# A change to a kernel

A Trainium2 kernel in Tile. Each change is traced through the code before it is run; then its result is given, and at the end why.

## The inputs

From the reference program:

~~~python
D_MODEL = 1024
BATCH = 1
SEQ = 512
DEPTH = 1
RET_HEADS = 4
RET_QK_DIM = 128
RET_V_DIM = 256
RET_CHUNK = 128
RET_QK_WIDTH = RET_HEADS * RET_QK_DIM
RET_V_WIDTH = RET_HEADS * RET_V_DIM
ROPE_BASE = 10000.0
SGU_GROUPS = 4
SGU_GROUP_DIM = 256
SGU_CHUNK = 128
SGU_WIDTH = SGU_GROUPS * SGU_GROUP_DIM
IN_WIDTHS = (RET_QK_WIDTH, RET_QK_WIDTH, RET_V_WIDTH, RET_V_WIDTH, SGU_WIDTH, SGU_WIDTH, D_MODEL, D_MODEL)
IN_WIDTH = 7168
IN_SPLITS = (512, 1024, 2048, 3072, 4096, 5120, 6144)
PEER_HEADS = 8
PEER_N_KEYS = 128
PEER_N_EXPERTS = PEER_N_KEYS * PEER_N_KEYS
PEER_KEY_DIM = 256
PEER_HALF = PEER_KEY_DIM // 2
PEER_TOPK = 16
PEER_TOKEN_BLOCK = 128
N_MOD = 6
EPS = 1e-6
kernel_name = "hybrid_retention_sgu_peer_block"
_first_inputs = setup_inputs
_narrow_inputs = setup_inputs
~~~

The reference program's inputs, by name, type and shape:

~~~text
x: float32 [1, 512, 1024]
c: float32 [1, 1024]
w_ada: float32 [1, 1024, 6144]
b_ada: float32 [1, 6144]
norm1_g: float32 [1, 1024]
w_in: float32 [1, 1024, 7168]
ret_gn_g: float32 [1, 1024]
sgu_ln_g: float32 [1, 1024]
sgu_ln_b: float32 [1, 1024]
sgu_w: float32 [1, 4, 128, 128]
sgu_b: float32 [1, 4, 128]
w_ret_out: float32 [1, 1024, 1024]
w_sgu_out: float32 [1, 1024, 1024]
w_out: float32 [1, 1024, 1024]
norm2_g: float32 [1, 1024]
peer_w_q: float32 [1, 1024, 2048]
peer_sub_keys: float32 [1, 8, 2, 128, 128]
peer_u: float32 [1, 16384, 1024]
peer_v: float32 [1, 16384, 1024]
final_g: float32 [1024]
~~~

## The kernel

This version passes the check below. Parts that the changes do not touch are left out, as marked.

~~~python
from contextlib import ExitStack
import numpy as np
import concourse.bass as bass
import concourse.tile as tile
from concourse import mybir
from concourse._compat import with_exitstack
from concourse.masks import make_identity
F32 = mybir.dt.float32
F32R = mybir.dt.float32r
F16 = mybir.dt.float16
BF16 = mybir.dt.bfloat16
I32 = mybir.dt.int32
U32 = mybir.dt.uint32
AF = mybir.ActivationFunctionType
OP = mybir.AluOpType
AX = mybir.AxisListType
S, D = 512, 1024
NT = S // 128
ND = D // 128
H = 4
PH = 8
NHP = 2 * PH
K = 16
NA = 3
TP = 128 * NA
HC = 64
TA = TP - HC
EPS = 1e-6
CAND = 16 + 7 * 8 + 8
NEG = -3.0e38
TB = 32
TO = 16
# ... lines 33 to 39 stand in the diff
        self.nc, self.pool, self.units = nc, pool, []
        self.ra, self.sa = 5, 3
        self.nd = self.ns = self.ng = 0
        self.raw, self.hl = {}, {}
        self.plain = set()
    def add(self, ap, prep=None, plain=False):
        self.units.append((ap, prep))
        if plain:
            self.plain.add(len(self.units) - 1)
    def dma(self, upto):
        while self.nd < min(upto, len(self.units)):
            t = self.pool.tile([128, 1024], F32, name="raw", tag="raw", bufs=5)
            self.nc.sync.dma_start(t, self.units[self.nd][0])
            self.raw[self.nd] = t
            self.nd += 1
    def prep(self, k):
        ap, f = self.units[k]
        if f is not None:
            f(self.raw[k])
            self.units[k] = (ap, None)
    def split(self, upto):
        while self.ns < min(upto, len(self.units)):
            k = self.ns
            self.dma(k + 1)
            if k in self.plain:
                self.ns += 1
                continue
            self.prep(k)
            r = self.raw.pop(k)
            h = self.pool.tile([128, 1024], F32R, name="wh", tag="wh", bufs=4)
            l = self.pool.tile([128, 1024], F32R, name="wl", tag="wl", bufs=4)
            self.nc.scalar.copy(h, r)
            if k + 1 in self.raw:
                self.prep(k + 1)
            self.nc.vector.tensor_tensor(l, r, h.bitcast(F32), op=OP.subtract)
            self.hl[k] = (h, l)
            self.ns += 1
    def get(self):
        k = self.ng
        self.ng += 1
        self.dma(k + self.ra)
        self.split(k + self.sa)
        self.split(k + 1)
        return self.raw.pop(k) if k in self.plain else self.hl.pop(k)
def plan():
    steps, bq, dq, pend = [], [], [], []
    t = {"P": 0.0, "V": 0.0, "n": 0, "credit": 0.0, "go": False}
    def ahead():
        while pend and pend[0][0] <= t["P"]:
            _, st, c = pend.pop(0)
            steps.append(st)
            t["P"] += c
        steps.append(("U", t["n"]))
        t["n"] += 1
        t["P"] += 4.35
        if t["go"]:
            t["credit"] += GPU
    def pump():
        while (bq or dq) and t["V"] <= t["P"] + 6.0:
            if t["credit"] >= 1.0:
                t["credit"] -= 1.0
                steps.append(("gather",))
                t["V"] += 1.3
                continue
            st, c, after = (bq or dq).pop(0)
            while len(pend) > 1:
                steps.append(pend[0][1])
# ... lines 107 to 113 stand in the diff
                pend.append((t["V"] + 1.0, after[0], after[1]))
    def score(hp):
        steps.append(("score", hp))
        t["P"] += 0.9
        dq.append((("st1", hp), 3.2, None))
        if hp % 2:
            dq.append((("st2", hp // 2), 3.4, None))
# ... lines 121 to 126 stand in the diff
    ahead()
    for g in range(4):
        for u in range(4):
            if g and u:
                score(4 * (g - 1) + u)
# ... lines 132 to 146 stand in the diff
        dq.append((("list", i, 1), 4.2 if i else 4.8, (("listT", i), 0.8)))
    dq.append((("wstart",), 0.0, None))
    for b in range(TA // TO):
        dq.append((("oh", b), 4.6, (("wmm", b), 1.8)))
    while bq or dq:
        pump()
        if bq or dq:
            ahead()
    while pend:
        ahead()
    for _ in range(t["n"] % 2):
        ahead()
    return steps, t["n"]
@with_exitstack
def block_kernel(ctx: ExitStack, tc: tile.TileContext, a, out, dbg=None):
    nc = tc.nc
    V, A, P, T = nc.vector, nc.scalar, nc.gpsimd, nc.tensor
    def pool(name, bufs=1, side=None, space=None):
        kw = {} if space is None else {"space": space}
        return tc.tile_pool(name=name, bufs=bufs, side=side, reuse_waits="tile", **kw) if space is None \
            else tc.tile_pool(name=name, bufs=bufs, **kw)
    def dump(name, ap, slot=None):
        if dbg is not None and name in dbg:
            nc.sync.dma_start(dbg[name] if slot is None else dbg[name][slot], ap)
    psum = ctx.enter_context(pool("psum", bufs=8, space=bass.MemoryType.PSUM))
    cp = ctx.enter_context(pool("cp"))
    dr = ctx.enter_context(pool("dr", space=bass.MemoryType.DRAM))
    ctx.enter_context(tc.manual_schedule())
# ... lines 175 to 177 left out
    def small(p, shape, dt=F32, tag="sm"):
# ... lines 179 to 181 left out
    def rsqrt(p, dst, src, n, mul, tag):
# ... lines 183 to 185 left out
        A.activation(w, src, AF.Sqrt, scale=mul, bias=epsb)
        V.tensor_scalar(m, src, mul, EPS, op0=OP.mult, op1=OP.add)
        V.reciprocal(r, w)
# ... lines 189 to 193 left out
        V.tensor_scalar(w, w, -0.5, 1.5, op0=OP.mult, op1=OP.add)
        V.tensor_tensor(dst, w, r, op=OP.mult)
    wt = ctx.enter_context(pool("wt"))
    big_p = ctx.enter_context(pool("big"))
    tmp2_cm = pool("tmp2"); tmp2 = tmp2_cm.__enter__()
    tmp_cm = pool("tmp"); tmp = tmp_cm.__enter__()
    def big(shape, dt, name):
        return big_p.tile(shape, dt, name=name, tag="big", bufs=6)
# ... lines 202 to 212 left out
    def ada_dma(k, where=None, eng=None):
        ada_raw[k] = []
        for h in range(2):
            t = where[:, h] if where is not None else tmp.tile([128, 4, 256], F32, name="ada", tag="ada", bufs=4)
            (eng or P).dma_start(t, a["w_ada"][k, h])
            ada_raw[k].append(t)
    def ada_acc(k):
        acc = [tmp.tile([128, 256], F32, name="acc%d" % h, tag="acc", bufs=4) for h in range(2)]
        raw = ada_raw.pop(k)
        for j in range(4):
            for h in range(2):
# ... lines 224 to 226 left out
                else:
                    V.scalar_tensor_tensor(acc[h], raw[h][:, j, :], cT[:, kc:kc + 1], acc[h], op0=OP.mult, op1=OP.add)
        V.tensor_tensor(acc[0], acc[0], acc[1], op=OP.add)
        return acc[0]
    mod = cp.tile([128, 4, 8], F32, name="mod")
    def ada_sum(acc, which, d, gcol):
# ... lines 233 to 236 left out
        V.tensor_tensor(b, ps[:, 0:2], cols[:, gcol + 1:gcol + 3, d], op=OP.add)
        V.tensor_scalar(mod[:, 2 * which + 1, d:d + 1], mod[:, 2 * which + 1, d:d + 1], 1.0, cols[:, gcol, d:d + 1],
                        op0=OP.add, op1=OP.mult)
    gates = cp.tile([128, 2, D], F32, name="gates")
    def gate_sum(acc, which, q):
# ... lines 242 to 244 left out
        V.tensor_tensor(g, ps[:, 0:256], g, op=OP.add)
    GQ, GK, GV, GG, GU, GSV, GA, GB = 0, 1, 2, 4, 6, 8, 10, 12
    ws = Stream(nc, wt)
    def add_group(w, g):
        for u in range(4):
            ws.add(w[g, u])
    def add_two(w, prep=None):
        for u in range(4):
            for g in range(2):
                ws.add(w[g, u], None if prep is None else (lambda r, g=g: prep(r, g)))
# ... lines 255 to 264 left out
    def gate_prep(r, g):
        V.tensor_tensor(r.rearrange("p (a n) -> p a n", a=2), r.rearrange("p (a n) -> p a n", a=2),
                        gates[:, 0:1, g * 512:(g + 1) * 512].to_broadcast([128, 2, 512]), op=OP.mult)
# ... lines 268 to 272 left out
    while ia < NAH or jf < NCH:
        if jf < NCH and (jf < NAH + PRE or (jf - NAH - PRE) * (NAH - 6) < ia * (NCH - NAH - PRE)):
            items.append((jf, True))
            jf += 1
        else:
            items.append((ia, False))
            ia += 1
    for st in steps:
        if st[0] == "U":
            ws.add(a["uT"][st[1]], plain=True)
        elif st[0] == "q":
            ws.add(a["w_q"][st[1], st[2]])
    for i in range(PRE):
        ws.add(a["uT"][items[i][0]])
    for i in range(NCH):
        if PRE <= i + LA < NCH and items[i + LA][1]:
            ws.add(a["uT"][items[i + LA][0]])
        ws.add(a["v"][items[i][0] * 128:(items[i][0] + 1) * 128, :])
    def unit_mm(mode, u, wH, wL, sH, sL, targets, dds=(0, 1)):
        wH = wH.rearrange("p (a n) -> p a n", a=2)
        wL = wL.rearrange("p (a n) -> p a n", a=2)
        for ps, b in targets:
            ab = slice(b * 128, (b + 1) * 128)
# ... lines 296 to 306 left out
    def gemm(mode, sH, sL, evict, hooks=None, tiles=(0, 1, 2, 3)):
        banks = {}
        for u in range(4):
            wH, wL = ws.get()
# ... lines 311 to 317 left out
    xn = big([128, NT, D], F32, "xn")
    stage = [big([128, 2, 2, 4, 256], F32, "stage") for _ in range(3)]
# ... lines 320 to 322 left out
    ws.dma(1)
    ada_dma(1, stage[0][:, 1], nc.sync)
    ws.dma(2)
    for k in range(2, 6):
        ada_dma(k, stage[k // 2][:, k % 2], nc.sync)
        if k < 5:
            ws.dma(k + 1)
# ... lines 330 to 334 left out
    for t in range(NT):
        scr = tmp2.tile([128, D], BF16, name="scr4", tag="t2", bufs=5)
        A.activation(scr, xn[:, t, :], AF.Square, accum_out=ss[:, t:t + 1])
    rsqrt(cp, rs, ss, NT, 1.0 / D, "rq")
# ... lines 339 to 343 left out
    hH = big([128, ND, S], F32R, "hH")
    hL = big([128, ND, S], F32R, "hL")
# ... lines 346 to 353 left out
    def to_hT(d, ps):
        w = tmp2.tile([128, S], F32, name="ht", tag="t2", bufs=5)
        A.activation(w, ps, AF.Identity, bias=mod[:, 0, d:d + 1], scale=mod[:, 1, d:d + 1])
        A.copy(hH[:, d, :], w)
        V.tensor_tensor(hL[:, d, :], w, hH[:, d, :].bitcast(F32), op=OP.subtract)
# ... lines 359 to 363 left out
    def warm_up(n):
        for _ in range(n):
            T.matmul(warm[:, 0:128], ones, ident, start=True, stop=True)
    warm_up(50)
    ws.ra, ws.sa = 0, 0
# ... lines 369 to 383 left out
    ws.split(1)
    st_c(0)
    ws.split(2)
    for d in range(ND):
        st_b(d + 1)
        st_a(d + 2)
        ws.split(d + 3)
        if d == 3:
            ws.dma(10)
        st_c(d + 1)
        if d == 0:
            banks0 = [(bank(), b) for b in range(4)]
            banks1 = [(bank(), b) for b in range(2)]
            ws.dma(6)
            for k in (6, 7):
                ada_dma(k, None, nc.sync)
                ws.dma(k + 1)
        if d % 2 == 0:
            wu = [ws.get(), ws.get()]
        for (wH, wL), bs in zip(wu, (banks0, banks1)):
            unit_mm("nat", d // 2, wH, wL, hH, hL, bs, dds=(d % 2,))
    lnr = big([128, 2, D], F32, "lnr")
    svg = big([128, NT, D], F32, "svg")
    nc.sync.dma_start(lnr[:, 0, :], a["ln_g"].to_broadcast([128, D]))
    nc.sync.dma_start(lnr[:, 1, :], a["ln_b"].to_broadcast([128, D]))
    nc.sync.dma_start(rope, a["rope"])
    nc.sync.dma_start(wsT, a["wsT"])
    nc.sync.dma_start(bsb, a["sgu_b"].to_broadcast([128, 512]).rearrange("p (g t) -> p g t", g=4))
    nc.sync.dma_start(gates[:, 0, :], a["b_ada"][2:3, :].to_broadcast([128, D]))
    nc.sync.dma_start(gates[:, 1, :], a["b_ada"][5:6, :].to_broadcast([128, D]))
    ws.dma(12)
    for g in range(4):
        P.affine_select(wsT[:, g, :], wsT[:, g, :], pattern=[[1, 128]], compare_op=OP.is_ge, fill=0.0,
# ... lines 417 to 419 left out
    ws.ra, ws.sa = 5, 3
# ... lines 421 to 428 left out
    def ada_bg():
        if ada_wait:
# ... lines 431 to 433 left out
            elif k < 20:
# ... lines 435 to 441 left out
        ada_wait.append((k, ada_acc(k)))
# ... lines 443 to 448 left out
    def ln_stats():
        for t in range(NT):
            st = tmp.tile([128, 2, 6], F32, name="st", tag="st", bufs=2)
# ... lines 452 to 455 left out
    def ln_apply(t):
        v = svg[:, t, :]
        V.scalar_tensor_tensor(v, v, mv[:, t, 0:1], lnr[:, 0, :], op0=OP.subtract, op1=OP.mult)
        V.scalar_tensor_tensor(v, v, lrs[:, t:t + 1], lnr[:, 1, :], op0=OP.mult, op1=OP.add)
    qk = big([128, 2, H, S], F32, "qk")
    def ev_rope(w):
        def f(b, ps):
            x = ps.rearrange("p (h d) -> p h d", h=H)
            x1, x2 = x[:, :, 0:64], x[:, :, 64:128]
            cb = rope[:, b, 0:1, :].to_broadcast([128, H, 64])
            sb = rope[:, b, 1:2, :].to_broadcast([128, H, 64])
            r = tmp2.tile([128, H, 128], F32, name="rr", tag="t2", bufs=5)
            u = tmp.tile([128, H, 64], F32, name="ru", tag="ru", bufs=2)
            V.tensor_tensor(r[:, :, 0:64], x1, cb, op=OP.mult)
            V.tensor_tensor(u, x2, sb, op=OP.mult)
            V.tensor_tensor(r[:, :, 0:64], r[:, :, 0:64], u, op=OP.subtract)
            u = tmp.tile([128, H, 64], F32, name="ru", tag="ru", bufs=2)
            V.tensor_tensor(r[:, :, 64:128], x1, sb, op=OP.mult)
            V.tensor_tensor(u, x2, cb, op=OP.mult)
            V.tensor_tensor(r[:, :, 64:128], r[:, :, 64:128], u, op=OP.add)
            pend.append((w, b, r))
        return f
    pend = []
    def rope_tr():
# ... lines 480 to 483 left out
        A.copy(qk[:, w, :, b * 128:(b + 1) * 128], ps.rearrange("p (h t) -> p h t", h=H))
    yH = yL = None
    mixed = {}
    def mix(cc):
# ... lines 488 to 492 left out
        m = tmp2.tile([128, NT, 128], F32, name="mx", tag="t2", bufs=5)
        V.tensor_tensor(m, ps.rearrange("p (n t) -> p n t", n=NT), bsb[:, g:g + 1, :].to_broadcast([128, NT, 128]),
                        op=OP.add)
        mixed[cc] = m
    def split_y(cc):
        m = mixed.pop(cc).rearrange("p n t -> p (n t)")
        A.copy(yH[:, cc, :], m)
        V.tensor_tensor(yL[:, cc, :], m, yH[:, cc, :].bitcast(F32), op=OP.subtract)
    def ev_u(g):
        def f(b, ps):
            cc = 4 * g + b
            u = tmp2.tile([128, S], F32, name="ug", tag="t2", bufs=5)
# ... lines 505 to 515 left out
    yH = big([128, ND, S], F32R, "yH")
    yL = big([128, ND, S], F32R, "yL")
# ... lines 518 to 526 left out
    brb = big([128, ND, S], F32, "brb")
# ... lines 528 to 542 left out
    def dec_load(h):
        dec[h] = tmp.tile([128, S], F32, name="dec", tag="dec", bufs=2)
        P.dma_start(dec[h], a["decay"][h])
    def scores(h):
        p = tmp.tile([128, 1024], F32, name="PT", tag="ada", bufs=4)
        p2 = tmp.tile([128, 256], F32, name="PT2", tag="pt2", bufs=3)
# ... lines 549 to 558 left out
    v = big([128, NT, D], F32, "v")
    def ev_v(g):
        def f(b, ps):
            A.copy(v[:, b, g * 512:(g + 1) * 512], ps)
        return f
    z = big([128, NT, D], F32, "z")
    hmv = cp.tile([128, NT, H, 2], F32, name="hmv")
    hrs = cp.tile([128, NT, H], F32, name="hrs")
    def pv(i, hp):
        ps = bank()
        for hh in range(2):
            h = 2 * hp + hh
# ... lines 571 to 573 left out
        A.copy(z[:, i, hp * 512:(hp + 1) * 512], ps)
        for hh in range(2):
            st = tmp.tile([128, 2, 6], F32, name="st", tag="st", bufs=2)
            V.bn_stats(st[:, 0, :], ps[:, hh * 256:(hh + 1) * 256])
            V.bn_aggr(hmv[:, i, 2 * hp + hh, :], st[:, 0, :])
# ... lines 579 to 581 left out
    def hn_apply(i):
        for h in range(H):
            zz = z[:, i, h * 256:(h + 1) * 256]
            V.tensor_scalar(zz, zz, hmv[:, i, h, 0:1], hrs[:, i, h:h + 1], op0=OP.subtract, op1=OP.mult)
# ... lines 586 to 591 left out
    def ev_g(g):
        def f(b, ps):
            s_ = tmp2.tile([128, 512], F32, name="sg", tag="t2", bufs=5)
# ... lines 595 to 598 left out
    def zT(cc):
# ... lines 600 to 604 left out
        V.scalar_tensor_tensor(zL[:, cc, :], ps, gc, zH[:, cc, :].bitcast(F32), op0=OP.mult, op1=OP.subtract)
# ... lines 606 to 614 left out
    zH = big([128, ND, S], F32R, "zH")
    zL = big([128, ND, S], F32R, "zL")
    sga = None
    def ev_ga(g):
        def f(b, ps):
            nonlocal sga
            if sga is None:
                sga = big([128, ND, S], F32, "sga")
# ... lines 623 to 628 left out
    mH = big([128, ND, S], F32R, "mH")
    mL = big([128, ND, S], F32R, "mL")
    def ev_ret(g):
        def f(b, ps):
            dm = 4 * g + b
            w = tmp2.tile([128, S], F32, name="mg", tag="t2", bufs=5)
            V.tensor_tensor(w, ps, sga[:, dm, :], op=OP.mult)
            V.tensor_tensor(w, w, brb[:, dm, :], op=OP.add)
            A.copy(mH[:, dm, :], w)
            V.tensor_tensor(mL[:, dm, :], w, mH[:, dm, :].bitcast(F32), op=OP.subtract)
# ... lines 639 to 648 left out
    kp = ctx.enter_context(pool("kp", side="right"))
    tk_cm = pool("tk", side="right"); tkp = tk_cm.__enter__()
    x2 = big([128, NT, D], F32, "x2")
    xn2 = big([128, NT, D], F32, "xn2")
    x2d = dr.tile([NT, 128, D], F32, name="x2d")
# ... lines 654 to 657 left out
    bk = [[bank() for _ in range(4)] for _ in range(2)]
    last = []
    for u in range(4):
        for g in range(2):
            if u >= 2:
                ws.sa = 0
            w = ws.get()
            if u < 2:
                unit_mm("nat", u, w[0], w[1], mH, mL, [(bk[g][b], b) for b in range(NT)])
            else:
                last.append((u, g, w))
# ... lines 669 to 671 left out
    def x2_tile(t):
        for g in range(2):
            xx = x2[:, t, g * 512:(g + 1) * 512]
            V.tensor_tensor(xx, bk[g][t], xx, op=OP.add)
        P.dma_start(x2d[t], x2[:, t, :])
        A.activation(xn2[:, t, :], x2[:, t, :], AF.Square, accum_out=ss2[:, t:t + 1])
    def xn2_tile(t):
        rsqrt(kp, rs2[:, t:t + 1], ss2[:, t:t + 1], 1, 1.0 / D, "r2")
        V.tensor_scalar(xn2[:, t, 0:512], x2[:, t, 0:512], rs2[:, t:t + 1], None, op0=OP.mult)
        A.activation(xn2[:, t, 512:1024], x2[:, t, 512:1024], AF.Copy, scale=rs2[:, t:t + 1])
    h2H = big([128, ND, S], F32R, "h2H")
    h2L = big([128, ND, S], F32R, "h2L")
    h2B = kp.tile([128, D], F32, name="h2B")
    h2d = dr.tile([HC, D], F32, name="h2d")
    def h2w(t):
        if t < NA:
            return h2F[:, :, t * 128:(t + 1) * 128]
        return x2[:, t, :].rearrange("p (d t) -> p d t", d=ND)
    def h2_tile(t):
        w = h2w(t)
        pq = []
        for q in range(2):
            ps = bank()
            pq.append(ps)
# ... lines 696 to 698 left out
        for q in range(2):
            for i in range(4):
                d = 4 * q + i
                pi = pq[q][:, i * 128:(i + 1) * 128]
                if q:
                    V.tensor_scalar(w[:, d, :], pi, mod[:, 3, d:d + 1], mod[:, 2, d:d + 1], op0=OP.mult, op1=OP.add)
                else:
                    A.activation(w[:, d, :], pi, AF.Identity, bias=mod[:, 2, d:d + 1], scale=mod[:, 3, d:d + 1])
    def h2_split(t):
        ts = slice(t * 128, (t + 1) * 128)
        w = h2w(t)
        for q in range(2):
            dq = slice(4 * q, 4 * q + 4)
            A.copy(h2H[:, dq, ts], w[:, dq, :])
            V.tensor_tensor(h2L[:, dq, ts], w[:, dq, :], h2H[:, dq, ts].bitcast(F32), op=OP.subtract)
        if t in (0, NA):
            for q in range(2):
# ... lines 716 to 718 left out
                if t:
                    A.copy(h2B[:, q * 512:(q + 1) * 512], ps)
                else:
                    hc = xn2[:HC, 0, q * 512:(q + 1) * 512]
                    A.copy(hc, ps[:HC, :])
# ... lines 724 to 727 left out
    for t in range(NA):
        x2_mm(t + 1)
        if t < NA - 1:
# ... lines 731 to 734 left out
        else:
            ws.split(ws.ng + 1)
            h2_tile(t)
            h2_split(t)
            ws.split(ws.ng + 2)
            x2_tile(t + 1)
            xn2_tile(t + 1)
    ws.sa = 3
    def chain_b():
        h2_tile(NA)
        h2_split(NA)
    sd = dr.tile([NAH // 2, 128, 2, TA], F32, name="sd")
    sp_t = [None]
    def u_mm(parts=((0, TA),)):
        h, l = ws.get()
# ... lines 750 to 752 left out
        for p, q in parts:
            for d in range(ND):
                cs = slice(HC + p, HC + q)
# ... lines 756 to 759 left out
    def ahead(c):
        r = ws.get().rearrange("p (d k) -> p d k", d=ND)
# ... lines 762 to 765 left out
        if c % 2 == 0:
            sp_t[0] = kp.tile([128, 2, TA], F32, name="spl", tag="spl", bufs=2)
# ... lines 768 to 770 left out
    keysT, qp = None, None
    MV = tkp.tile([128, NT, NHP, K], F32, name="MV")
    MI = tkp.tile([128, NT, NHP, K], U32, name="MI")
    CT = tkp.tile([128, NT, PH, K], F32, name="CT")
    CI = tkp.tile([128, NT, PH, K], U32, name="CI")
# ... lines 776 to 787 left out
    def stage1(sets):
        top16([(MV[:, t, hp, :], MI[:, t, hp, :], x, tkp.tile([128, 128], F32, name="wk", tag="wk", bufs=4))
               for t, hp, x in sets])
    def stage2(sets):
        r = []
        for t, h in sets:
            c = tkp.tile([128, CAND], F32, name="cand", tag="cand", bufs=3)
            wk = tkp.tile([128, CAND], F32, name="cwk", tag="cwk", bufs=3)
            s1, s2 = MV[:, t, 2 * h, :], MV[:, t, 2 * h + 1, :]
            V.tensor_scalar(c[:, 0:16], s2, s1[:, 0:1], None, op0=OP.add)
            V.tensor_tensor(c[:, 16:72].rearrange("p (r c) -> p r c", c=8),
                            s1[:, 1:8].rearrange("p (r o) -> p r o", o=1).to_broadcast([128, 7, 8]),
                            s2[:, 0:8].rearrange("p (o c) -> p o c", o=1).to_broadcast([128, 7, 8]), op=OP.add)
            V.tensor_scalar(c[:, 72:CAND], s1[:, 8:16], s2[:, 0:1], None, op0=OP.add)
            r.append((CT[:, t, h, :], CI[:, t, h, :], c, wk))
        top16(r)
    qn, qs, s_a = [0], {}, {}
    def q_unit(g, u):
        nonlocal qbanks
        w = ws.get()
# ... lines 808 to 810 left out
        if u == 3:
            for ps, b in qbanks:
                q = qp[:, (qn[0] % 4) * 512:(qn[0] % 4 + 1) * 512]
                qn[0] += 1
                A.copy(q, ps)
                qs[4 * g + b] = q
    qbanks = None
    def score(hp):
        q = qs.pop(hp)
        ps = bank()
        for t in range(NT):
            T.matmul(ps[:, t * 128:(t + 1) * 128], q[:, t * 128:(t + 1) * 128], keysT[:, hp, :], start=True, stop=True)
        i = hp % 15
        s = (qp[:, 2048 + i * TP:2048 + (i + 1) * TP] if i < 5 else lt[:, (i - 5) * TP:(i - 4) * TP])
        s = s.rearrange("p (t n) -> p t n", t=NA)
        A.copy(s, ps[:, :TP].rearrange("p (t n) -> p t n", t=NA))
        A.copy(s_b[:, hp, :], ps[:, TP:S])
        s_a[hp] = s
    NJ = PH * K
    IN = kp.tile([128, 128], F16, name="IN")
    P.iota(IN, pattern=[[1, 128]], base=0, channel_multiplier=0, allow_small_or_imprecise_dtypes=True)
    E_IDX = kp.tile([128, NJ], U32, name="eidx")
    gB = kp.tile([128, NJ], F32, name="gB")
    HJ = NJ // 2
# ... lines 835 to 838 left out
    def prep(tiles, g, st):
        n = len(tiles)
        t0 = tiles[0]
        w = n * NJ
        ii = qp[:, 0:w].bitcast(I32)
        pf, fi, u = (qp[:, i * st:i * st + w] for i in range(1, 4))
        ib = qp[:, 4 * st:4 * st + w].bitcast(BF16).rearrange("p (h w j) -> p h w j", w=2, j=K)
        sm = qp[:, 5 * st:5 * st + n * PH]
        def v3(x):
            return x.rearrange("p (h j) -> p h j", j=K)
        x = CT[:, t0:t0 + n].rearrange("p t h j -> p (t h) j")
        gv = v3(g)
        A.copy(pf, CI[:, t0:t0 + n].rearrange("p t h j -> p (t h j)"))
        V.tensor_tensor(gv, x, x[:, :, 0:1].to_broadcast([128, n * PH, K]), op=OP.subtract)
        A.activation(g, g, AF.Exp)
        V.tensor_scalar(ii, pf, 8.0, 8.0, op0=OP.max, op1=OP.subtract)
        V.tensor_scalar(ii, ii, 3, None, op0=OP.arith_shift_right)
        V.tensor_copy(fi, ii)
        V.tensor_scalar(u, fi, 1.0, 8.0, op0=OP.min, op1=OP.mult)
        V.scalar_tensor_tensor(pf, fi, -8.0, pf, op0=OP.mult, op1=OP.add)
        V.tensor_reduce(sm, gv, axis=AX.X, op=OP.add)
        V.tensor_tensor(pf, pf, u, op=OP.subtract)
        V.reciprocal(sm, sm)
        V.scalar_tensor_tensor(u, fi, 8.0, pf, op0=OP.is_ge, op1=OP.mult)
        V.tensor_tensor(ib[:, :, 0, :], v3(fi), v3(u), op=OP.add)
        V.tensor_tensor(ib[:, :, 1, :], v3(pf), v3(u), op=OP.subtract)
        V.tensor_tensor(gv, gv, sm.rearrange("p (h o) -> p h o", o=1).to_broadcast([128, n * PH, K]), op=OP.mult)
        return ib.rearrange("p h w j -> p (h w j)")
    def resolve_a(t, ib, lt):
        e = lt[:, 0:2048].bitcast(BF16).rearrange("p (i q) -> p i q", i=K)
        mx = lt[:, 2048:4096].bitcast(BF16)
        A.copy(mx.rearrange("p (i q j) -> p i q j", i=K, j=K),
               MI[:, t].rearrange("p q (i o) -> p i q o", o=1).to_broadcast([128, K, NHP, K]))
        for i in range(K):
            V.tensor_scalar(e[:, i, :], ib, float(i), None, op0=OP.is_equal)
    def resolve_b(lt, k1, k2):
        e = lt[:, 0:2048].bitcast(BF16).rearrange("p (i q) -> p i q", i=K)
        mx = lt[:, 2048:4096].bitcast(BF16)
        ef = e.rearrange("p i q -> p (i q)")
        V.tensor_tensor(ef, ef, mx, op=OP.mult)
        n = 2 * NJ * K // 2
        while n > 2 * NJ:
            V.tensor_tensor(ef[:, 0:n], ef[:, 0:n], ef[:, n:2 * n], op=OP.add)
            n //= 2
        ev = e.rearrange("p i (h w j) -> p i h w j", w=2, j=K)
        for w, dst in ((0, k1), (1, k2)):
            V.tensor_tensor(dst.rearrange("p (h j) -> p h j", h=PH), ev[:, 0, :, w, :], ev[:, 1, :, w, :], op=OP.add)
    gA = ibA = None
    kk = {}
    def soft():
        nonlocal gA, ibA
        gA = qp[:, 2624:2624 + NA * NJ]
        ibA = prep(range(NA), gA, 512)
    def lists(t, part):
        if part == 0:
            resolve_a(t, ibA[:, t * 2 * NJ:(t + 1) * 2 * NJ], lt)
            return
        o = 3072 + (t % 2) * 256
        kk[t] = (qp[:, o:o + 128], qp[:, o + 128:o + 256])
        resolve_b(lt, *kk[t])
        if t == 0:
            kc = lt[:HC, 0:NJ]
            ec = lt[:HC, NJ:2 * NJ].bitcast(U32)
            V.scalar_tensor_tensor(kc, kk[t][0][:HC], 128.0, kk[t][1][:HC], op0=OP.mult, op1=OP.add)
            V.tensor_copy(ec, kc)
            A.copy(EC_IDX[:HC, :], ec[:, :HJ])
            P.dma_start(EC_IDX[HC:, :], ec[:, HJ:])
            A.copy(gC[:HC, :], gA[:HC, 0:HJ])
            P.dma_start(gC[HC:, :], gA[:HC, HJ:NJ])
        dump("k1", kk[t][0], t)
        dump("k2", kk[t][1], t)
        dump("g", gA[:, t * NJ:(t + 1) * NJ], t)
    def lists_t(t):
# ... lines 912 to 915 left out
        n = 128 - f
        ts = slice(t * 128 + f - HC, (t + 1) * 128 - HC)
        o = 3584 + (t % 2) * 256
        gt = qp[:, o:o + 128]
        gh = qp[:, o + 128:o + 192].bitcast(F16)
        gl = qp[:, o + 192:o + 256].bitcast(F16)
        A.activation(gt, ps[:, 256:384], AF.Copy, scale=GSC)
        A.copy(gh, gt)
        P.tensor_tensor(gl, gt, gh, op=OP.subtract)
        def wide(x):
            return x[:, f:128].rearrange("p (t o) -> p t o", o=1).to_broadcast([128, n, 4])
        A.copy(KX[:, ts, :], wide(ps[:, 0:128]))
# ... lines 928 to 947 stand in the diff
    ohA = ohB = None
    def w_setup():
        nonlocal ohB, IX, KX, K2, GX
        ohB = big([128, 8192], F16, "ohB")
        IX = ohB[:, 4096:6144].rearrange("p (a n) -> p a n", a=32)
        KX = ohB[:, 6144:6144 + 4 * TA].rearrange("p (t f) -> p t f", f=4)
        K2 = ohB[:, 7680:7680 + TA]
        GX = kp.tile([128, 2, TA, 4], F16, name="GX")
        P.iota(IX.rearrange("p a (t f) -> p a t f", f=4), pattern=[[4, 32], [0, TO], [1, 4]], base=0,
               channel_multiplier=0, allow_small_or_imprecise_dtypes=True)
    IX = KX = K2 = None
    K2X = {}
    def k2_wide(b):
        if b < TA // TO:
            K2X[b] = wx.tile([128, TO, 128], F16, name="k2x", tag="k2x", bufs=2)
            A.copy(K2X[b], K2[:, b * TO:(b + 1) * TO].rearrange("p (t o) -> p t o", o=1).to_broadcast([128, TO, 128]))
    def onehots(b):
        ts = slice(b * TO, (b + 1) * TO)
        def bc(x):
            return x.rearrange("p (o t) f -> p o (t f)", o=1).to_broadcast([128, 32, TO * 4])
# ... lines 968 to 972 left out
        V.tensor_tensor(Al, bc(KX[:, ts, :]), IX, op=OP.is_equal)
        V.tensor_tensor(B_, K2X.pop(b), IN.rearrange("p (o n) -> p o n", o=1).to_broadcast([128, TO, 128]),
                        op=OP.is_equal)
# ... lines 976 to 978 left out
    def wmm(b):
        B_, Ah, Al = OH.pop(b)
        s, r = divmod(b * TO, TB)
        if r == 0:
            stg[s] = big([128, 128, TB], F32, "stg")
# ... lines 984 to 992 left out
        if r + TO == TB:
            P.dma_start(wd[:, :, s].rearrange("q k f t -> k q f t"), stg.pop(s).rearrange("p (q f) t -> p q f t", f=4))
    wx = None
    dots = kp.tile([128, NJ], F32, name="dots")
    dotC = kp.tile([128, HJ], F32, name="dotC")
    NGT = 2 * NJ + 2 * HJ
    def seg(i):
        if i < 2 * NJ:
            return ("u", "v")[i // NJ], i % NJ, E_IDX, (h2B, dots, gB, accB, NJ)
        i -= 2 * NJ
        return ("u", "v")[i // HJ], i % HJ, EC_IDX, (h2C, dotC, gC, accC, HJ)
    accB = accC = h2C = None
# ... lines 1005 to 1014 stand in the diff
                             in_offset=bass.IndirectOffsetOnAxis(ap=ix[:, j:j + 1], axis=0))
        gt_t[i] = r
    def consume():
        i = ng[1]
        ng[1] += 1
        r = gt_t.pop(i)
        tab, j, _, (hx, dt, gx, acc, nj) = seg(i)
        if tab == "u":
            V.scalar_tensor_tensor(r, r, 1.0, hx, op0=OP.mult, op1=OP.mult, accum_out=dt[:, j:j + 1])
            if j == nj - 1:
                A.activation(dt, dt, AF.Gelu)
                V.tensor_tensor(dt, dt, gx, op=OP.mult)
        else:
            V.scalar_tensor_tensor(acc, r, dt[:, j:j + 1], acc, op0=OP.mult, op1=OP.add)
    for st in steps:
        k = st[0]
        if k == "U":
            ahead(st[1])
        elif k == "chainB":
            chain_b()
            keysT = big([128, 2 * NHP, 128], F32, "keysT")
            P.dma_start(keysT[:, :NHP, :], a["keysT"])
# ... lines 1037 to 1043 stand in the diff
            score(st[1])
        elif k == "st1":
            s = s_a.pop(st[1])
            stage1([(t, st[1], s[:, t, :]) for t in range(NA)])
        elif k == "st2":
            stage2([(t, st[1]) for t in range(NA)])
        elif k == "soft":
            soft()
# ... lines 1052 to 1057 stand in the diff
        elif k == "bst2":
# ... lines 1059 to 1068 stand in the diff
            tk_cm.__exit__(None, None, None)
# ... lines 1070 to 1082 stand in the diff
    dump("h2B", h2B)
# ... lines 1084 to 1093 stand in the diff
    h2C = mn.tile([128, D], F32, name="h2C")
    for f in (0, HC):
        nc.sync.dma_start(h2C[f:f + HC, :], h2d)
    gr = [big([128, 4, D], F32, "gr") for _ in range(2)]
    NG = 8
    wq_t, s_t, gs_t, at = {}, {}, {}, {}
    nw = {False: 0, True: 0}
    def w_load(q):
        wq_t[q] = wq_r[q[0]][:, nw[q[0]] % 2]
        nw[q[0]] += 1
        nc.sync.dma_start(wq_t[q], wd[q[1]])
    def s_load(pr):
        s_t[pr] = kp.tile([128, 2, TA], F32, name="sp2", tag="spl", bufs=2)
        nc.sync.dma_start(s_t[pr], sd[pr])
    def a_make(c, isfull, between=None):
        g = gs_t.pop(c) if isfull else s_t[c // 2][:, c % 2, :]
        w = mn.tile([128, TA], F32, name="aw", tag="aw", bufs=2)
        hl = mn.tile([128, 2 * TA + HC], F32R, name="ah", tag="ah", bufs=4)
# ... lines 1112 to 1114 left out
        A.copy(h, w)
        A.copy(hl[:, TA:TA + HC], w[:, 0:HC])
        if between is not None:
            between()
        V.tensor_tensor(l, w, h.bitcast(F32), op=OP.subtract)
        at[c] = hl
    accs = None
    def v_mm(i, tiles, vhl, hl, halves=(0, 1)):
        vh, vl = vhl
        st, sp = (i == 0), (i == NCH - 1)
        for t in tiles:
            if t == 0:
                x = hl[:, TA:TA + 128]
                runs = ((x, vh, st, False), (x, vl, False, sp))
            else:
                o = HC + (t - 1) * 128
                h, l = hl[:, o:o + 128], hl[:, TA + HC + o:TA + HC + o + 128]
                runs = ((h, vh, st, False), (h, vl, False, False), (l, vh, False, sp))
# ... lines 1133 to 1139 stand in the diff
    def gathers(n):
        cap[0] = min(cap[0] + RAMP, NG - 1)
        while ng[0] < min(NGT, ng[1] + int(cap[0])):
            gather()
        for _ in range(n):
            if ng[1] < NGT:
                consume()
                gather()
    gring = [gr[i // 4][:, i % 4, :] for i in range(NG)]
    loads = []
    seen = set()
    for i, (c, f) in enumerate(items):
        for key, fn in (() if f else ((("s", c // 2), lambda c=c: s_load(c // 2)),)) + \
                ((("w", f, c // 4), lambda c=c, f=f: w_load((f, c // 4))),):
            if key not in seen:
                seen.add(key)
                loads.append((i, fn))
    lp = [0]
    def load_upto(i):
        while lp[0] < len(loads) and loads[lp[0]][0] <= i:
            loads[lp[0]][1]()
            lp[0] += 1
    def do_u(i):
        if i < NCH and items[i][1]:
            ps = u_mm()
            g = mn.tile([128, TA], F32, name="gs", tag="gs", bufs=PRE)
            A.activation(g, ps[:, :TA], AF.Gelu)
            gs_t[items[i][0]] = g
    x3 = fo = None
    ss3 = mn.tile([128, NT], F32, name="ss3")
    ss4 = mn.tile([128, 1], F32, name="ss4")
    rs3 = mn.tile([128, NT], F32, name="rs3")
    def fin_load():
        nonlocal x3, fo
        x3 = big([128, NT, D], F32, "x3")
        fo = big([128, NT, D], F32, "fo")
# ... lines 1176 to 1183 stand in the diff
        nonlocal part
        part = gr[1][:, 0:2, :]
        P.dma_start(part[:HC, 1, :], accC[HC:, :])
    def half_a():
        for e in range(2):
            A.copy(part[:, 0, HV[e]], accs[e])
        nc.sync.dma_start(part[HC:, 1, :], part[:HC, 0, :])
        A.copy(part[:HC, 0, :], accC[:HC, :])
    def half_res():
        V.tensor_tensor(part[:, 0, :], part[:, 0, :], part[:, 1, :], op=OP.add)
        V.tensor_tensor(part[:, 0, :], part[:, 0, :], gates[:, 1, :], op=OP.mult)
        V.tensor_tensor(x3[:, 0, :], x3[:, 0, :], part[:, 0, :], op=OP.add)
# ... lines 1196 to 1202 stand in the diff
            V.tensor_tensor(x3[:, t, HV[e]], x3[:, t, HV[e]], w[e], op=OP.add)
        sq(t, slice(0, D), ss3[:, t:t + 1])
        V.tensor_tensor(fo[:, t, :], x3[:, t, :], fo[:, NA, :], op=OP.mult)
    def fin(t):
        rsqrt(mn, rs3[:, t:t + 1], ss3[:, t:t + 1], 1, 1.0 / D, "r3")
# ... lines 1208 to 1214 stand in the diff
    def fin_half(t):
        for e in range(2):
            V.tensor_tensor(fo[:, t, HV[e]], x3[:, t, HV[e]], fo[:, NA, HV[e]], op=OP.mult)
        V.tensor_tensor(ss4, ss4, ss3[:, t:t + 1], op=OP.add)
        rsqrt(mn, rs3[:, t:t + 1], ss4, 1, 1.0 / D, "r3")
        ts = slice(t * 128, (t + 1) * 128)
        V.tensor_scalar(fo[:, t, HV[0]], fo[:, t, HV[0]], rs3[:, t:t + 1], None, op0=OP.mult)
        A.activation(fo[:, t, HV[1]], fo[:, t, HV[1]], AF.Copy, scale=rs3[:, t:t + 1])
        for e in range(2):
            nc.sync.dma_start(out[ts, HV[e]], fo[:, t, HV[e]])
    def fin_b(k):
        x, w = x3[:, NA, :] if k else None, fo[:, 0, :] if k else None
        if k == 0:
            fin_load()
        elif k == 3:
            A.activation(dummy, ones[:, 0:1], AF.Sqrt)
            P.tensor_tensor(w, accB, gates[:, 1, :], op=OP.mult)
            P.tensor_tensor(x, x, w, op=OP.add)
        elif k == 5:
            sq(NA, slice(0, D), ss3[:, NA:NT])
        elif k == 6:
            rsqrt(mn, rs3[:, NA:NT], ss3[:, NA:NT], 1, 1.0 / D, "r3")
        elif k == 7:
            A.activation(x, x, AF.Copy, scale=rs3[:, NA:NT])
            P.tensor_tensor(x, x, fo[:, NA, :], op=OP.mult)
            P.dma_start(out[NA * 128:, :], x)
    for i in range(PRE):
# ... lines 1242 to 1249 left out
    left = NGT - ng[1]
    cost = [1 + (PRE <= i + LA and items[i + LA][1]) for i in range(NCH - LAST)]
    per = left / (sum(cost) - 4)
    since = 0
    assert not any(f for _, f in items[-LAST - LA:])
    for i in range(NCH - LAST):
        if i == NCH - LAST - 1:
            ws.sa = 4
        if i + LA >= PRE:
            do_u(i + LA)
        v_mm(i, range(NA), ws.get(), at.pop(items[i][0]))
# ... lines 1261 to 1268 left out
    for i in range(NCH - LAST, NCH):
        fin_l.append((i, ws.get(), at.pop(items[i][0])))
        if i == NCH - LAST:
            for t in range(NA):
# ... lines 1273 to 1278 left out
    assert since > 7 and ng[1] == NGT
    half_b()
    for t in range(NA - 1):
# ... lines 1282 to 1290 left out
    for e in range(2):
        for i, vhl, hl in fin_l:
            v_mm(i, (NA - 1,), vhl, hl, (e,))
        res_half(NA - 1, e)
    fin_half(NA - 1)
# ... lines 1296 to 1305 left out
def layout(i):
# ... lines 1307 to 1336 left out
    r["keysT"] = np.ascontiguousarray(i["peer_sub_keys"][0].reshape(16, 128, 128).transpose(2, 0, 1))
# ... lines 1338 to 1343 left out
def kernel(**inputs):
# ... lines 1345 to 1350 left out
    out = nc.dram_tensor("out_0_dram", (S, D), F32, kind="ExternalOutput").ap()
# ... lines 1352 to 1354 left out
    return r.results[0]["out_0_dram"].reshape(1, S, D)
~~~

## The check

Each version is built for the chip and then run in the instruction-level simulator with its race detector on. The run must end, and the outputs must be finite and agree with the reference within bounds. A version can fail by a data race, a semaphore race, a deadlock, NaN or inf, wrong values, a read of memory that it has not written, or a refusal by the build. The simulator fills memory that was never written with NaN and refuses most reads of bytes that still belong to an earlier tile. Tile gives a tile its slot at its first write; tiles of one tag take their slots in the order in which the code first writes them, while other ready work may be reordered; a deadlock over slots is found when the kernel is built.

## Change 1, to the kernel above

~~~diff
--- before.py
+++ after.py
@@ -33,7 +33,7 @@
 GSC = 2.0 ** 14
 GPU = 1.5
 LA = 2
-PRE = 4
+PRE = 7
 RAMP = 0.5
 class Stream:
     def __init__(self, nc, pool):
@@ -107,7 +107,7 @@
                 t["P"] = max(t["P"], pend[0][0]) + pend[0][2]
                 pend.pop(0)
             steps.append(st)
-            if st[0] == "gstart":
+            if st[0] == "blist":
                 t["go"] = True
             t["V"] = max(t["V"], t["P"] - 2.0) + c
             if after is not None:
@@ -121,6 +121,7 @@
         if hp % 4 == 3:
             bq.append((("bst1", hp // 4), 4.2, None))
             bq.append((("bst2", hp // 4), 2.4, None))
+            bq.append((("blist", hp // 4), 5.0, None))
     ahead()
     ahead()
     steps.append(("chainB",))
@@ -132,15 +133,13 @@
             steps.append(("q", g, u))
             t["P"] += 5.2
             t["V"] += 1.15
+            if t["go"]:
+                t["credit"] += 1.0
             if g and not u:
                 score(4 * (g - 1))
             pump()
     for u in range(4):
         score(12 + u)
-    bq.append((("blist", 0), 4.0, None))
-    bq.append((("blist", 1), 3.4, None))
-    bq.append((("blist", 2), 4.2, None))
-    bq.append((("gstart",), 0.0, None))
     dq.append((("soft",), 4.0, None))
     for i in range(NA):
         dq.append((("list", i, 0), 3.4, None))
@@ -928,20 +927,58 @@
         A.copy(K2[:, ts], ps[:, 128 + f:256])
         A.copy(GX[:, 0, ts, :], wide(gh))
         A.copy(GX[:, 1, ts, :], wide(gl))
-    ibB = None
-    def b_lists(part):
-        nonlocal ibB
-        kf = keysT.rearrange("p a n -> p (a n)")
-        if part == 0:
-            ibB = prep([NA], gB, 128)
-            return
-        if part == 1:
-            resolve_a(NA, ibB, kf)
-            return
-        k1, k2 = qp[:, 768:896], qp[:, 896:1024]
-        resolve_b(kf, k1, k2)
+    HB = 2
+    WB = HB * K
+    def b_lists(g):
+        hs = slice(HB * g, HB * g + HB)
+        js = slice(WB * g, WB * g + WB)
+        def tb(n, dt=F32, tag=None):
+            return tkp.tile([128, n], dt, name="b" + tag, tag="b" + tag)
+        def v3(x):
+            return x.rearrange("p (h j) -> p h j", j=K)
+        pf, fi, u, sm = tb(WB, tag="pf"), tb(WB, tag="fi"), tb(WB, tag="u"), tb(HB, tag="sm")
+        ii = tb(WB, I32, "ii")
+        ibt = tb(2 * WB, BF16, "ib")
+        ib = ibt.rearrange("p (h w j) -> p h w j", w=2, j=K)
+        e = tkp.tile([128, K, 2 * WB], BF16, name="be", tag="be")
+        mx = tkp.tile([128, K, 2 * WB], BF16, name="bmx", tag="bmx")
+        gv = v3(gB[:, js])
+        x = CT[:, NA, hs]
+        A.copy(pf, CI[:, NA, hs].rearrange("p h j -> p (h j)"))
+        A.copy(mx.rearrange("p i (q j) -> p i q j", j=K),
+               MI[:, NA, 2 * HB * g:2 * HB * (g + 1)].rearrange("p q (i o) -> p i q o", o=1).to_broadcast(
+                   [128, K, 2 * HB, K]))
+        V.tensor_tensor(gv, x, x[:, :, 0:1].to_broadcast([128, HB, K]), op=OP.subtract)
+        A.activation(gB[:, js], gB[:, js], AF.Exp)
+        V.tensor_scalar(ii, pf, 8.0, 8.0, op0=OP.max, op1=OP.subtract)
+        V.tensor_scalar(ii, ii, 3, None, op0=OP.arith_shift_right)
+        V.tensor_copy(fi, ii)
+        V.tensor_scalar(u, fi, 1.0, 8.0, op0=OP.min, op1=OP.mult)
+        V.scalar_tensor_tensor(pf, fi, -8.0, pf, op0=OP.mult, op1=OP.add)
+        V.tensor_tensor(pf, pf, u, op=OP.subtract)
+        V.scalar_tensor_tensor(u, fi, 8.0, pf, op0=OP.is_ge, op1=OP.mult)
+        V.tensor_tensor(ib[:, :, 0, :], v3(fi), v3(u), op=OP.add)
+        V.tensor_tensor(ib[:, :, 1, :], v3(pf), v3(u), op=OP.subtract)
+        V.tensor_reduce(sm, gv, axis=AX.X, op=OP.add)
+        V.reciprocal(sm, sm)
+        V.tensor_tensor(gv, gv, sm.rearrange("p (h o) -> p h o", o=1).to_broadcast([128, HB, K]), op=OP.mult)
+        V.tensor_tensor(e, ibt.rearrange("p (o q) -> p o q", o=1).to_broadcast([128, K, 2 * WB]),
+                        IN[:, 0:K].rearrange("p (i o) -> p i o", o=1).to_broadcast([128, K, 2 * WB]), op=OP.is_equal)
+        ef = e.rearrange("p i q -> p (i q)")
+        V.tensor_tensor(ef, ef, mx.rearrange("p i q -> p (i q)"), op=OP.mult)
+        n = K * WB
+        while n > 2 * WB:
+            V.tensor_tensor(ef[:, 0:n], ef[:, 0:n], ef[:, n:2 * n], op=OP.add)
+            n //= 2
+        ev = e.rearrange("p i (h w j) -> p i h w j", w=2, j=K)
+        k1, k2 = tb(WB, tag="k1"), tb(WB, tag="k2")
+        for w, dst in ((0, k1), (1, k2)):
+            V.tensor_tensor(v3(dst), ev[:, 0, :, w, :], ev[:, 1, :, w, :], op=OP.add)
         V.scalar_tensor_tensor(k1, k1, 128.0, k2, op0=OP.mult, op1=OP.add)
-        V.tensor_copy(E_IDX, k1)
+        V.tensor_copy(E_IDX[:, js], k1)
+        nb[0] += WB
+        lim[0] = nb[0]
+    nb, lim = [0], [0]
     NB = TA // TB
     wd = dr.tile([32, 128, NB, 4, TB], F32, name="wd")
     OH, stg = {}, {}
@@ -1005,10 +1042,12 @@
     gt_t, gring, ng, gi = {}, [], [0, 0], [0]
     def gather():
         i = ng[0]
+        if i >= lim[0]:
+            return
         ng[0] += 1
-        if i >= NGT:
-            return
         r = gring[gi[0] % len(gring)]
+        if isinstance(r, str):
+            r = wt.tile([128, 1024], F32R, name="g" + r, tag=r, bufs=4).bitcast(F32)
         gi[0] += 1
         tab, j, ix, _ = seg(i)
         P.indirect_dma_start(out=r, out_offset=None, in_=a[tab],
@@ -1037,7 +1076,8 @@
             s_b = keysT[:, NHP:, :]
             qp = big([128, 4096], F32, "qp")
             lt = big([128, 4096], F32, "lt")
-            w_setup()
+            gw = big([128, 4, D], F32, "gw")
+            gring = [gw[:, i, :] for i in range(4)]
         elif k == "q":
             q_unit(st[1], st[2])
         elif k == "score":
@@ -1052,6 +1092,8 @@
         elif k == "list":
             lists(st[1], st[2])
         elif k == "listT":
+            if st[1] == 0:
+                w_setup()
             lists_t(st[1])
         elif k == "bst1":
             stage1([(NA, 4 * st[1] + i, s_b[:, 4 * st[1] + i, :]) for i in range(4)])
@@ -1059,10 +1101,7 @@
             stage2([(NA, 2 * st[1]), (NA, 2 * st[1] + 1)])
         elif k == "blist":
             b_lists(st[1])
-        elif k == "gstart":
-            gw = big([128, 4, D], F32, "gw")
-            gring = [gw[:, i, :] for i in range(4)]
-            for _ in range(4):
+            while ng[0] - ng[1] < len(gring) and ng[0] < lim[0]:
                 gather()
         elif k == "wstart":
             dump("MV", MV)
@@ -1070,13 +1109,15 @@
             wx_cm = pool("wx", side="right")
             wx = wx_cm.__enter__()
             ohA = big([128, 8192], F16, "ohA")
-            gring = [wx.tile([128, D], F32, name="gw%d" % i) for i in range(3)]
+            gring = ["wh", "wl"] * 3
+            ws.sa = 1
             k2_wide(0)
         elif k == "oh":
             onehots(st[1])
         elif k == "gather":
-            consume()
-            while ng[0] - ng[1] < len(gring):
+            if ng[1] < ng[0]:
+                consume()
+            while ng[0] - ng[1] < len(gring) and ng[0] < lim[0]:
                 gather()
         elif k == "wmm":
             wmm(st[1])
@@ -1084,10 +1125,10 @@
     dump("wd", wd)
     while ng[1] < ng[0]:
         consume()
+    ws.sa = 3
     wx_cm.__exit__(None, None, None)
     hf_cm.__exit__(None, None, None)
     mn = ctx.enter_context(pool("mn"))
-    tmp2 = ctx.enter_context(pool("tmp3"))
     wq_f = [big([128, 4096], F32, "wqb") for _ in range(2)]
     wq_r = {f: wq_f[f][:, :8 * TA].rearrange("p (r b f t) -> p r b f t", r=2, b=NB, f=4) for f in (False, True)}
     accB, accC = (wq_f[f][:, 8 * TA:8 * TA + D] for f in (False, True))
@@ -1133,7 +1174,7 @@
             for x, y, s0, s1 in runs:
                 for e in halves:
                     T.matmul(accs[2 * t + e], x, y[:, e * 512:(e + 1) * 512], start=s0, stop=s1)
-    V.memset(accB, 0.0)
+    lim[0] = NGT
     V.memset(accB, 0.0)
     V.memset(accC, 0.0)
     cap = [2.0]
@@ -1176,8 +1217,12 @@
         P.dma_start(x3[:, NA, :], x2d[NA])
         P.dma_start(fo[:, NA, :], a["final_g"].to_broadcast([128, D]))
     HV = [slice(0, 512), slice(512, 1024)]
+    ns = [0]
+    def scratch():
+        ns[0] += 1
+        return gr[0][:, ns[0] // 2 % 4, ns[0] % 2 * 512:ns[0] % 2 * 512 + 512]
     def sq(t, es, dst):
-        scr = tmp2.tile([128, D], BF16, name="scr4", tag="t2", bufs=5)
+        scr = scratch().bitcast(BF16)
         A.activation(scr[:, es], x3[:, t, es], AF.Square, accum_out=dst)
     part = None
     def half_b():
@@ -1196,7 +1241,7 @@
         sq(0, slice(0, D), ss3[:, 0:1])
         V.tensor_tensor(fo[:, 0, :], x3[:, 0, :], fo[:, NA, :], op=OP.mult)
     def res(t):
-        w = [tmp2.tile([128, 512], F32, name="fw", tag="t2", bufs=5) for _ in range(2)]
+        w = [scratch() for _ in range(2)]
         for e in range(2):
             V.tensor_tensor(w[e], accs[2 * t + e], gates[:, 1, HV[e]], op=OP.mult)
         for e in range(2):
@@ -1208,7 +1253,7 @@
         A.activation(fo[:, t, :], fo[:, t, :], AF.Copy, scale=rs3[:, t:t + 1])
         nc.sync.dma_start(out[t * 128:(t + 1) * 128, :], fo[:, t, :])
     def res_half(t, e):
-        w = tmp2.tile([128, 512], F32, name="fw", tag="t2", bufs=5)
+        w = scratch()
         V.tensor_tensor(w, accs[2 * t + e], gates[:, 1, HV[e]], op=OP.mult)
         V.tensor_tensor(x3[:, t, HV[e]], x3[:, t, HV[e]], w, op=OP.add)
         sq(t, HV[e], ss3[:, t:t + 1] if e == 0 else ss4)
~~~

### Trace

1. Hunks in order.
 - `PRE` 4→7: `items`, stream order, `gs` bufs.
 - `plan()`: `go` is set at `blist`; `blist` g is queued behind `bst2` g; each `q` unit adds credit 1.0 once `go` is set; `gstart` is gone.
 - `b_lists(g)` is rewritten over `tkp` tiles, writing `gB` and `E_IDX` 32 columns at a time; `nb`, `lim` are new.
 - `gather()` is bounded by `lim[0]`; ring entries may be the tags `wh`/`wl`.
 - `gw` (tag `big`) moves to chainB and `w_setup` (`ohB`) to `listT` 0.
 - `wstart`: ring of six tags, `ws.sa = 1`, restored to 3 after the steps; the three `wx` ring tiles go.
 - Pool `tmp3` goes; `scratch()` hands out halves of `gr[0]`.
 - The duplicated `V.memset(accB, 0.0)` becomes `lim[0] = NGT`.

2. `plan()`. `pump` pops `(bq or dq)`, so `bst1`, `bst2`, `blist` of one g leave in that order, and every `bq` entry leaves before `soft`, which is queued only after score(15). Once `go` is set, one U (4.35) adds 1.5 credits, costing 1.95 of V, so the final loop still drains the queues. `n` is still made even.

3. `b_lists` indices. `bst1` g sorts hp 4g..4g+3 and `bst2` g does heads 2g, 2g+1. `hs` is 2g:2g+2; `MI[:, NA, 4g:4g+4]` holds the same four hp, and hp = 2h+w matches `(h w j)` in `ib`. `js` is 32g:32g+32, so g = 0..3 covers 0..127. The reads follow their writers.

4. `b_lists` arithmetic. `e` has 16*64 = 1024 elements. The loop has n = 512, 256, 128, and stops at 64, leaving i = 0 and 1 in the first 128 elements; `ev[:, 0] + ev[:, 1]` ends the sum. Only one i matches, so bf16 holds an index up to 127 exactly. `IN[:, 0:K]` is 0..15 in F16 from the iota, written before the step loop; `ib` is bf16 with small integers. The Trainium skill's VectorE page gives fp32 compute inside, so mixing the two dtypes in `is_equal` is exact. The row rank formulas repeat those in `prep`. `gv` is exponentiated before `tensor_reduce`, and `sm` is inverted before the product. All scratch is SBUF, on V and A only.

5. Can an index be gathered before it exists? `lim[0] = nb[0]` follows the write of `E_IDX[:, js]`, and `gather` returns at `i >= lim[0]`. First trip: lim 32, gathers 0..3. Last: lim 128, so i ≤ 127, always table u with `h2B`, which chain_b wrote. `accB`, still None in this phase, is not used. At j = 127 `gx` is `gB`, complete after g = 3, because i ≥ 96 is gathered only then. Closed.

6. Ring on `gw`. At most 4 are outstanding (`while ng[0] - ng[1] < len(gring)`), `gi` moves with `ng[0]`, so slots are distinct. The `gather` step guards `consume` by `ng[1] < ng[0]`. After the switch, old APs stay in `gt_t` and are consumed in order.

7. Ring on tags. Six outstanding are at most 3 `wh` and 3 `wl`, against bufs=4. The fifth new tile of a tag reuses one whose `consume` was written earlier. The first ones reuse slots of the q units, all taken by `get` before `wstart`. Do stream splits compete? U units are plain, and `split` skips them without a tile. With `sa = 1`, `split(k + 1)` never passes the current U, so the PRE non-plain units are not split while `sa` is 1. `while ng[1] < ng[0]: consume()` precedes `ws.sa = 3`. The tile is [128,1024] F32R viewed as F32, the same 4 bytes; the DMA has no cast. No cycle.

8. `big` slots, six. Before chainB: mH, mL, x2, xn2, h2H, h2L. keysT, qp, lt, gw need four: mH and mL are finished; x2 and xn2 are last read in `chain_b`, which runs first. `gw` may be first written before `lt`, but both slots are free. `ohB` at `listT` 0 needs keysT: its readers are `score` and `bst1` (through `s_b`), all before `soft` by step 2, and `b_lists` no longer uses it. `ohA` takes lt after `list` 2,1, with `listT` 2 pending possibly on qp.

9. `stg`. Two slots remain: qp after `listT` 2, which leaves `pend` ahead of `wmm` 0, and gw after its four outstanding gathers are consumed. Could stg[1], first written at `wmm` 2, come sooner? An `oh` costs 4.6 of V while its `wmm` adds 1.8 to P, and a U leaves about 2.4 beside its gathers, so each `oh` has a little over one U and nearly two `gather` steps. Three `oh` steps give over four consumes. Closed on the printed rates.

10. Who reads KX, K2, GX before `w_setup`? `lists_t(0)` is the first, and the call stands directly before it.

11. Space. `tk` printed: 12288 (MV, MI, CT, CI) + 2048 (wk) + 1920 (cand, cwk) = 16256. New: 7*128 + 32 + 4096 = 5024, giving 21280. The old `wx` had at least 8192 + 12288 = 20480 under the same h2F. Is the 800-byte excess fatal? The old `mn` phase, with h2F (12288) gone, held h2C 4096, gs 5120, aw 2560, ah 11264, tmp3 10240 = 33280, which compares with 12288 + 21280 = 33568 now: 288 bytes more, less the old phase's small tiles. `cp` and other tiles are left out, so the absolute total cannot be formed. `mn` now loses 10240 and gains 3840.

12. PRE = 7. The first seven items are full, matching the seven added uT units. `gs` has bufs=PRE, so seven `do_u` fit before a pop. In the main loop `i + LA >= PRE` matches `PRE <= i + LA`. `wq` is a two-deep ring: three groups can begin within seven items, and the prologue's `load_upto` arguments are left out, so that cannot be judged.

13. `gather` in the main phase: `lim[0] = NGT` precedes `gathers`. `ng[0]` no longer passes NGT, and the loops bound by `min(NGT, ...)` and `ng[1] < NGT` end. One memset of accB remains before its accumulation.

14. `scratch()`: `sq` gets 512 F32 = 1024 bf16, matching `scr[:, es]`. `part` is in `gr[1]`, so disjoint. Does `gr[0]` still carry a gather? `half_b`, `half_res`, `res` follow the assert `ng[1] == NGT`. The early user is `fin_b(5)`, writing slot 0's second half; its caller is left out. `fin_load` needs h2H and h2L slots, hence follows the last `do_u`, near i = NCH - 9 by the `NAH - 6` ratio; k = 5 is then about five trips later, while `per` spends the gathers four cost units before the loop's end. The printed pace puts gathers first, though the exact condition is unseen. Within `gr[0]`, eight halves rotate, and reuse is ordered as tile dependencies.

15. Weighing. No printed line yields a fault. The riskiest new access is the gather into `wh`/`wl` slots, closed by `ws.sa = 1` with plain U units and the consume loop before `ws.sa = 3`. Residual risks are `scratch()` at `fin_b(5)`, the prologue loads, and a space margin of a few hundred bytes. The forecast is that the version passes.

Verdict before the run: it passes the check (chance of passing: 76 in 100).

### Result

The version passed the check.

## Why change 1 passed

A near version deadlocked:

~~~text
DeadlockException: Deadlock detected!
Tile wh_7956 (needed by I-7958, InstTensorCopy from kernel.py::71) is waiting for a slot of tag 'wh' (without tag= or offset=, a tile's tag is its name) of pool 'wt' (bufs=4); all of that tag's slots are held by gwh_7623, gwh_7687, gwh_7757, gwh_7846.
Tile raw_8087 (needed by I-8088, InstDMACopy from kernel.py::52) is waiting for a slot of tag 'raw' (without tag= or offset=, a tile's tag is its name) of pool 'wt' (bufs=5); all of that tag's slots are held by raw_7832, raw_7900, raw_7954, raw_8012, raw_8054.
If the tiles on a line above must be live at the same time, raise bufs= for their tag or give some of them another tag.
[cut]
~~~

From that version to this one:

~~~diff
--- before.py
+++ after.py
@@ -1110,5 +1110,6 @@
             wx = wx_cm.__enter__()
             ohA = big([128, 8192], F16, "ohA")
-            gring = ["wh", "wl"] * 4
+            gring = ["wh", "wl"] * 3
+            ws.sa = 1
             k2_wide(0)
         elif k == "oh":
@@ -1125,4 +1126,5 @@
     while ng[1] < ng[0]:
         consume()
+    ws.sa = 3
     wx_cm.__exit__(None, None, None)
     hf_cm.__exit__(None, None, None)
~~~

The easiest place to break is the ring that shares tags `wh` and `wl` (bufs=4) with `split`. `gring = ["wh", "wl"] * 3` keeps at most three gather tiles per tag outstanding, so one slot stays free. `ws.sa = 1` makes `get` call `self.split(k + 1)` at most, which reaches only the current U unit. That unit is plain, so it takes no tile. The uT units after the last U are not plain. They are split only after `while ng[1] < ng[0]: consume()`, which stands before `ws.sa = 3`.

The near version had `* 4` and kept `sa` at 3. Its message shows all four `wh` slots held by `gwh_7623`, `gwh_7687`, `gwh_7757`, `gwh_7846`, while `wh_7956` waits at an `InstTensorCopy`, likely `self.nc.scalar.copy(h, r)`. Those slots free only through `consume`, a Vector instruction. The closing edge is likely Vector's in-order queue: the `V.tensor_tensor` that makes `l` from `h` stands ahead of that `consume`. The `raw` wait follows, since unsplit raw tiles keep their slots.

With `* 3` alone, `split(k + 3)` at the last two U units would take one `wh` slot each, two in all where one is free, so likely the same stop (not run). The slot rule comes from the message; the counts come from the code.

The trace in hindsight. The forecast was right, and step 7 decided it: it counted three outstanding tiles per tag against four slots and closed the look-ahead with `sa = 1`, the two things the near version lacked. Recounted and held: 1024 elements in `e`, 5024 new bytes, 21280 against 20480, 33568 against 33280. Step 12 left the prologue loads open. Step 14 rested on an unseen caller and an estimated pace for `fin_b(5)`. Step 11 could not form the absolute total. Step 9 rested on planner rates. The pass settles these doubts for the checked build and simulator run, not for timing on a chip.

To carry over. When gather tiles borrow the tags of a prefetching stream, add the outstanding gathers per tag to the tiles the stream's look-ahead can split before the next `consume`, and compare with `bufs`, especially where plain units give way to split ones.
